# A change to a kernel

A Trainium2 kernel in Tile. Each change is traced through the code before it is run; then its result is given, and at the end why.

## The inputs

From the reference program:

~~~python
D_MODEL = 1024
BATCH = 1
SEQ = 512
DEPTH = 2
MEM_LEN = 256
D_FF = 2816
FFN_RES = 0.5
EPS = 1e-6
MIX_W = D_MODEL
CONV_W = D_MODEL // 4
CONV_LEN = 3
HG_HEAD_DIM = 64
HG_W = 3 * D_MODEL // 8
HG_HEADS = HG_W // HG_HEAD_DIM
HG_EXP_CLIP = 80.0
RW_HEAD_DIM = 64
RW_W = MIX_W - CONV_W - HG_W
RW_HEADS = RW_W // RW_HEAD_DIM
RW_DECAY_RANK = 64
RW_A_RANK = 64
RW_G_RANK = 128
RW_PROJ = 3 * RW_W + RW_DECAY_RANK + RW_A_RANK + RW_G_RANK
RW_SPLITS = (RW_W, 2 * RW_W, 3 * RW_W, 3 * RW_W + RW_DECAY_RANK, 3 * RW_W + RW_DECAY_RANK + RW_A_RANK)
RW_DECAY_SCALE = 0.606531
RW_GN_EPS = 64e-5
CONV_PROJ = 3 * CONV_W
HG_PROJ = 4 * HG_W
IN_W = CONV_PROJ + HG_PROJ + RW_PROJ
CHUNK = 64
XA_HEADS = 4
XA_HEAD_DIM = D_MODEL // XA_HEADS
DEPTH_2 = 1
A_HEADS = 4
A_QK_DIM = 64
A_V_DIM = 2 * A_QK_DIM
B_HEADS = 4
B_HEAD_DIM = 64
DILATED_PATTERNS = ((128, 1), (512, 4), (2048, 16))
DILATED_BLK = 128
C_HEADS = 4
C_HEAD_DIM = 64
IDX_HEADS = 8
IDX_DIM = 64
TOPK_MAX = 256
def setup_inputs(seed=0):
    out = dict(first_inputs(seed))
    for name, value in second_inputs(seed + 1).items():
        if name != "x":
            out[name + "_2"] = value
    return out
def setup_inputs(seed=0):
    import zlib
    import numpy as np
    out = dict(_drawn_inputs(seed))
    spreads = {}
    factors = {'conv_b': 3.071,
     'hgrn_lb_logits': 6.726,
     'hgrn_norm': 4.168,
     'rwkv_k_k': 6.96,
     'rwkv_ln_w': 4.694,
     'xattn_norm': 8.0,
     'mem_norm': 7.561,
     'ffn2_norm': 3.686,
     'lam_q1_2': 5.905,
     'lam_k1_2': 5.002,
     'norm_mem_2': 5.256,
     'norm_memkv_2': 3.691,
     'conv_b_2': 11.724,
     'lam_q2_2': 3.824,
     'lam_k2_2': 3.001}
    for name, (base, spread) in spreads.items():
        noise = np.random.default_rng([zlib.crc32(name.encode()), seed]).standard_normal(out[name].shape)
        drawn = base * np.exp(spread * noise) if base else spread * noise
        out[name] = jnp.asarray(drawn.astype(out[name].dtype))
    for name, factor in factors.items():
        out[name] = (out[name] * factor).astype(out[name].dtype)
    return out
~~~

## The kernel

This version passes the check below. Parts that the changes do not touch are left out, as marked.

~~~python
import math
from contextlib import ExitStack
import numpy as np
import concourse.bass as bass
import concourse.tile as tile
from concourse import mybir
FT = mybir.dt.float32
FR = mybir.dt.float32r
I32 = mybir.dt.int32
AF = mybir.ActivationFunctionType
OP = mybir.AluOpType
AX = mybir.AxisListType
PSUM = bass.MemoryType.PSUM
DRAM = bass.MemoryType.DRAM
S = 512
D = 1024
KD = D // 128
# ... lines 18 to 37 left out
class Cols:
    def __init__(self):
        self.at, self.n = {}, 0
    def add(self, name, n):
        self.at[name] = self.n
        self.n += n
VEC = Cols()
for _l in range(2):
    for _n, _c in (("ffn1_norm", 8), ("mix_norm", 8), ("conv_w", 6), ("conv_b", 2), ("hgrn_norm", 3),
# ... lines 47 to 49 left out
        VEC.add((_n, _l), _c)
for _n, _c in (("final_norm", 8), ("norm_mix_2", 8), ("subln_2", 1), ("norm_mem_2", 8), ("norm_memkv_2", 8),
               ("norm_ffn_2", 8), ("conv_w_2", 132), ("conv_b_2", 44), ("norm_final_2", 8), ("lam", 4)):
    VEC.add((_n, 0), _c)
CST = Cols()
for _n, _c in (("ident", 128), ("ic", 64), ("ones", 1), ("blk2", 2), ("reset", 512), ("smask", 256),
               ("lmask", 384), ("lmaskT", 64), ("causal", 128)):
    CST.add(_n, _c)
def constants():
    p = np.arange(128)
    c = np.zeros((128, CST.n), np.float32)
    def put(name, a):
        c[:, CST.at[name]:CST.at[name] + a.shape[1]] = a
    s, t = (p % 64)[:, None], np.arange(64)[None, :]
    put("ident", np.eye(128))
    put("ic", s == t)
    put("ones", np.ones((128, 1)))
    put("blk2", (p // 64)[:, None] == np.arange(2)[None, :])
    put("reset", np.broadcast_to((np.arange(512) % 64 != 0)[None, :], (128, 512)))
    strict, incl = (s < t) * 1.0, (s <= t) * 1.0
    put("smask", np.concatenate([-strict, incl, -strict, incl], 1))
    def low(r, q, n):
        return ((r // (2 * n) == q // (2 * n)) & (r // n % 2 == 1) & (q // n % 2 == 0)) | (r == q)
    put("lmask", np.concatenate([low(s, t, n) for n in (1, 2, 4, 8, 16, 32)], 1))
    put("lmaskT", low(t, s, 1))
    put("causal", np.where(np.arange(128)[None, :] <= p[:, None], 0.0, NEG))
    hm = np.concatenate([(s // (2 * n) == t // (2 * n)) & (s // n % 2 == 0) & (t // n % 2 == 1)
                         for n in (32, 16, 8, 4, 2, 1)], 1).astype(np.int32)
    dist = 511 - np.arange(640)
    n = np.maximum(dist, 0)
    nf = np.maximum(n, 1).astype(np.float32)
    large = 16 + (np.log(nf / np.float32(16)).astype(np.float32) / np.float32(math.log(128.0))
                  * np.float32(16)).astype(np.int32)
    b = np.where(n < 16, n, np.minimum(large, 31))
    onehot = ((np.arange(32)[:, None] == b[None, :]) & (dist >= 0)[None, :]).astype(np.float32)
    cnt = (dist <= 128) * 1 + ((dist % 4 == 0) & (dist <= 512)) * 1 + (dist % 16 == 0) * 1
    add = np.zeros((12, 640), np.float32)
# ... lines 87 to 99 stand in the diff
    rawp = pool("raw", 3)
# ... lines 101 to 133 stand in the diff
    lmask = [C("lmask", 384)[:, 64 * i:64 * i + 64] for i in range(6)]
    lmaskT = C("lmaskT", 64)
# ... lines 136 to 153 stand in the diff
    def gemm(w, u, act, evict, n=512):
        nk = len(act)
        hi, lo = unit(w, u, nk)
        ps = GP()[:, :n]
        for k, (xh, xl) in enumerate(act):
            c = slice(128 * k, 128 * k + 128)
            P.matmul(ps, lhsT=hi[:, c], rhs=xh, start=(k == 0), stop=False)
            P.matmul(ps, lhsT=hi[:, c], rhs=xl, start=False, stop=False)
            P.matmul(ps, lhsT=lo[:, c], rhs=xh, start=False, stop=(k == nk - 1))
        evict(ps)
    def split(src):
        hi, lo = F(), F()
        A.activation(hi, src, AF.Copy)
        V.tensor_sub(lo, src, hi.bitcast(FT))
        return hi, lo
    def col_sums(src, rhs, w, ntb=4):
        ps = MP()
        for tb in range(ntb):
            P.matmul(ps[:, w * tb:w * tb + w], lhsT=src[:, 128 * tb:128 * tb + 128], rhs=rhs,
                     start=True, stop=True)
        return ps[:, :w * ntb]
    def rows(col, w, ntb=4):
        ps = MP()
        if w == 2:
            wide = T()
            V.tensor_copy(wide.rearrange("p (n e) -> p n e", n=8), bc(col[:, :, None], [128, 8, 64]))
            col = wide
        for tb in range(ntb):
            c = bc(col[:, tb:tb + 1], [128, 128]) if w == 1 else col[:, 128 * tb:128 * tb + 128]
            P.transpose(ps[:, 128 * tb:128 * tb + 128], c, ident)
        return ps[:, :128 * ntb]
    def rstd(ps, n, scale, eps):
        t = SM(n)
        A.activation(t, ps, AF.Sqrt, scale=scale, bias=eps)
        r = SM(n)
        V.reciprocal(r, t)
# ... lines 190 to 199 left out
    def norm_rows():
        return rows(rstd(col_sums(ssq[0], ones, 1), 4, 1.0 / D, epsc[:, 0:1]), 1)
    def norm(gain, l=0):
        rb = norm_rows()
        xs = []
        for j in range(KD):
            t = T()
            V.scalar_tensor_tensor(t, R[j], vc(gain, j, l), rb, op0=OP.mult, op1=OP.mult)
            xs.append(split(t))
        return xs
    for j in range(KD):
        add_sq(j, R[j])
    def add_res(j, ps, scale, last):
        V.scalar_tensor_tensor(R[j], ps, scale, R[j], op0=OP.mult, op1=OP.add)
        if last:
            add_sq(j, R[j])
    def ffn(xn, w_in, w_out, scale, act):
        for th, (k0, n) in enumerate(THIRDS):
            hs = []
            for f in range(k0, k0 + n):
                hs.append(act(f, xn, w_in))
            for j in range(KD):
                gemm(w_out[th], j, hs, lambda ps: add_res(j, ps, scale, th == 2))
    def swiglu(f, xn, w):
        box = {}
        def ev_gate(ps):
            box["g"] = T()
            A.activation(box["g"], ps, AF.Silu)
        def ev_up(ps):
            V.tensor_mul(box["g"], box["g"], ps)
            box["h"] = split(box["g"])
# ... lines 231 to 233 left out
    def conv_glu(f, xn, w):
        box = {}
        def conv(ps, i):
            t = T()
            A.activation(t, ps, AF.Identity, scale=vc("conv_w_2", 88 + i), bias=vc("conv_b_2", i))
            V.scalar_tensor_tensor(t[:, 1:], ps[:, :511], vc("conv_w_2", 44 + i), t[:, 1:], op0=OP.mult, op1=OP.add)
            V.scalar_tensor_tensor(t[:, 2:], ps[:, :510], vc("conv_w_2", i), t[:, 2:], op0=OP.mult, op1=OP.add)
            return t
        def ev_gate(ps):
            box["g"] = conv(ps, f)
            A.activation(box["g"], box["g"], AF.Silu)
        def ev_up(ps):
            t = conv(ps, 22 + f)
            V.tensor_mul(t, t, box["g"])
            box["h"] = split(t)
        gemm(w, 2 * f, xn, ev_gate)
        gemm(w, 2 * f + 1, xn, ev_up)
        return box["h"]
    def mem_kv(mem, gain, l, w):
# ... lines 253 to 259 stand in the diff
            else:
                q = T()
                A.activation(q, t, AF.Square)
                V.tensor_add(s, s, q)
        V.tensor_add(s[:, :256], s[:, :256], s[:, 256:])
        rb = rows(rstd(col_sums(s, ones, 1, 2), 2, 1.0 / D, epsc[:, 0:1]), 1, 2)
        act = []
        for j in range(4):
            t = T()
            for i in range(2):
                c = slice(256 * i, 256 * i + 256)
                V.scalar_tensor_tensor(t[:, c], raw[j][:, c], vc(gain, 2 * j + i, l), rb, op0=OP.mult, op1=OP.mult)
            hi, lo = split(t)
            act += [(hi[:, :256], lo[:, :256]), (hi[:, 256:], lo[:, 256:])]
        ks, vs = [], [[T(), T()], [T(), T()]]
        for j in range(8):
            if j % 2 == 0:
                ks.append(T())
            kd = ks[-1][:, 256 * (j % 2):256 * (j % 2) + 256]
            gemm(w, j, act, lambda ps: A.activation(kd, ps, AF.Copy, scale=1.0 / 16), 256)
        for j in range(8):
# ... lines 281 to 286 left out
            for m in range(2):
                P.transpose(pt[:, 128 * m:128 * m + 128], box["t"][:, 128 * m:128 * m + 128], ident)
# ... lines 289 to 291 left out
    def mem_attn(xn, kv, wq, wo, last=True):
        ks, vs = kv
        os = []
        for h in range(4):
# ... lines 296 to 303 left out
            for tb2 in range(2):
                ps = MP()
                p = T()
                mx = SM(2)
                sm = SM(2)
                rc = SM(2)
                for e in range(2):
                    tb = 2 * tb2 + e
                    for i in range(2):
                        P.matmul(ps[:, 256 * e:256 * e + 256], lhsT=q[i][:, 128 * tb:128 * tb + 128],
# ... lines 314 to 335 left out
        for j in range(KD):
            gemm(wo, j, os, lambda ps: add_res(j, ps, 1.0, last))
    def to_tok(src, dst=None, scale=1.0):
        ps = MP()
        for tb in range(4):
            P.transpose(ps[:, 128 * tb:128 * tb + 128], src(tb), ident)
        if dst is None:
            dst = T()
            A.activation(dst, ps, AF.Copy, scale=scale)
            return dst
        A.activation(dst, ps.rearrange("p (b e) -> p b e", b=4), AF.Copy, scale=scale)
    QUAD = [(hh, cp) for cp in range(2) for hh in range(2)]
    hs_ = lambda h: slice(64 * h, 64 * h + 64)
    def rwkv_pair(i, l, td, sg, r, k, v, wa2, g2):
        pw, pa, pg = MP(), MP(), MP()
        c = slice(128 * i, 128 * i + 128)
        P.matmul(pw, lhsT=wa2[0:64, c], rhs=td[0:64], start=True, stop=True)
        P.matmul(pa, lhsT=wa2[64:128, c], rhs=td[64:128], start=True, stop=True)
        P.matmul(pg, lhsT=g2[:, c], rhs=sg, start=True, stop=True)
        sw, a, g = T(), T(), T()
        A.activation(sw, pw, AF.Sigmoid, bias=vc("rwkv_w0", i, l))
        A.activation(a, pa, AF.Sigmoid, bias=vc("rwkv_a0", i, l))
        A.activation(g, pg, AF.Copy)
        cum = T()
        V.tensor_tensor_scan(cum, reset, sw, 0.0, OP.mult, OP.add)
        c3 = cum.rearrange("p (c t) -> p c t", c=8)
        mid, dl, gl, em = SM(), SM(), SM(), SM()
# ... lines 363 to 365 left out
        V.tensor_sub(c3, c3, bc(mid[:, :, None], [128, 8, 64]))
        A.activation(gl, dl, AF.Exp, scale=-DECAY)
        A.activation(em, mid, AF.Exp, scale=DECAY)
        ep, en = T(), cum
        A.activation(ep, cum, AF.Exp, scale=-DECAY)
        A.activation(en, cum, AF.Exp, scale=DECAY)
        kk = T()
        sq = T()
        A.activation(sq, k, AF.Square, scale=vc("rwkv_k_k", i, l))
        V.tensor_scalar(kk, k, vc("rwkv_k_k", i, l), None, op0=OP.mult)
        n2 = col_sums(sq, blk2, 2)
        nr = SM()
        A.activation(nr, n2, AF.Sqrt)
        V.tensor_scalar(nr, nr, 1e-12, None, op0=OP.max)
        ni = SM()
        V.reciprocal(ni, nr)
# ... lines 382 to 384 left out
        V.scalar_tensor_tensor(k, t, 1.0, k, op0=OP.add, op1=OP.mult)
        rk = t
        V.scalar_tensor_tensor(rk, r, vc("rwkv_r_k", i, l), k, op0=OP.mult, op1=OP.mult)
        bo = SM()
        A.activation(bo, col_sums(rk, blk2, 2), AF.Copy)
        bv = T()
        V.tensor_mul(bv, v, rows(bo, 2))
        b = a
        V.tensor_mul(b, kk, a)
# ... lines 394 to 400 stand in the diff
        V.tensor_mul(a3[:, :, 0], kk3[:, :, 0], em)
        V.tensor_mul(ar[:, 1], r, ep)
        blk = lambda x: (lambda tb: x[:, 128 * tb:128 * tb + 128])
        btok, ktok, vtok = to_tok(blk(b)), to_tok(blk(kt)), to_tok(blk(v))
        wa = [T(), T()]
        wa4 = [x.rearrange("p (b w e) -> p b w e", b=4, w=2) for x in wa]
        ps = MP()
        for tb in range(4):
            P.transpose(ps[:, 128 * tb:128 * tb + 128], ar[:, 0, 128 * tb:128 * tb + 128], ident)
        p4 = ps.rearrange("p (b h e) -> p b h e", b=4, h=2)
        for hh in range(2):
            A.activation(wa4[hh][:, :, 1, :], p4[:, :, hh, :], AF.Copy, scale=-1.0)
        sc = [[T(), T()] for _ in range(2)]
        for q in range(2):
            pq = [MP(), MP()]
            for e in range(2):
                tb = 2 * q + e
                for x, lt in ((0, b), (1, kt)):
                    for hh, cp in QUAD:
                        ch = 2 * tb + cp
                        P.matmul(pq[hh][hs_(cp), 256 * e + 128 * x:256 * e + 128 * x + 128],
                                 lhsT=lt[hs_(hh), 64 * ch:64 * ch + 64],
                                 rhs=ar[hs_(hh), :, 64 * ch:64 * ch + 64], start=True, stop=True)
            for hh in range(2):
                V.tensor_mul(sc[hh][q].rearrange("p (e w) -> p e w", e=2), pq[hh].rearrange("p (e w) -> p e w", e=2),
                             bc(smask[:, None, :], [128, 2, 256]))
# ... lines 427 to 430 left out
        for hh in range(2):
            for q in range(2):
                lt = sc[hh][q].rearrange("p (e w) -> p e w", e=2)[:, :, 0:64]
                G.tensor_add(lt, lt, bc(ic[:, None, :], [128, 2, 64]))
                o = 256 * hh + 128 * q
                V.tensor_mul(Z[:, o:o + 128].rearrange("p (e w) -> p e w", e=2), lt,
                             bc(lmaskT[:, None, :], [128, 2, 64]))
        PR = [(hh, tb) for hh in range(2) for tb in range(4)]
        pc = lambda hh, tb: slice(256 * hh + 64 * tb, 256 * hh + 64 * tb + 64)
        def mm8(lhs, rhs):
            ps = MP()
            for hh, tb in PR:
                for cp in range(2):
                    P.matmul(ps[hs_(cp), pc(hh, tb)], lhsT=lhs(hh, tb)[hs_(cp)], rhs=rhs(hh, tb)[hs_(cp)],
                             start=True, stop=True)
            return ps
        def masked(ps, n):
            x = T()
            V.tensor_mul(x.rearrange("p (b w) -> p b w", b=8), ps.rearrange("p (b w) -> p b w", b=8),
                         bc(lmask[n][:, None, :], [128, 8, 64]))
# ... lines 451 to 455 left out
        at = lambda x: (lambda hh, tb: x[:, pc(hh, tb)])
# ... lines 457 to 507 left out
        py = MP()
# ... lines 509 to 523 left out
        A.activation(mean, col_sums(Y, blk2, 2), AF.Copy, scale=1.0 / 64)
# ... lines 525 to 532 left out
    def hgrn_pair(i, l, q, f, gs, v, lb, omlb):
# ... lines 534 to 548 left out
        def scores(lt, rt, evict):
            pq = [MP(), MP()]
            for tb in range(4):
                for hh, cp in QUAD:
                    c = slice(128 * tb + 64 * cp, 128 * tb + 64 * cp + 64)
                    P.matmul(pq[hh][hs_(cp), 64 * tb:64 * tb + 64], lhsT=lt[hs_(hh), c], rhs=rt[hs_(hh), c],
# ... lines 555 to 558 left out
        scores(k, q, lambda o, p: V.tensor_mul(o, p, bc(ic[:, None, :], [128, 4, 64])))
        for n, h in enumerate((32, 16, 8, 4, 2, 1)):
# ... lines 561 to 564 left out
            V.tensor_sub(v4(e)[:, :, 1, :], v4(b)[:, :, 1, :], bc(ref, [128, nb, h]))
            G.tensor_sub(v4(e)[:, :, 0, :], bc(ref, [128, nb, h]), v4(b)[:, :, 0, :])
            A.activation(e, e, AF.Exp)
            V.tensor_mul(v4(e)[:, :, 1, :], v4(e)[:, :, 1, :], v4(q)[:, :, 1, :])
            V.tensor_mul(v4(e)[:, :, 0, :], v4(e)[:, :, 0, :], v4(k)[:, :, 0, :])
            m = hm[:, 64 * n:64 * n + 64]
            scores(e, e, lambda o, p: V.copy_predicated(o, bc(m[:, None, :], [128, 4, 64]), p))
        tk = lambda x, hh, tb: x[:, 128 * tb + 64 * hh:128 * tb + 64 * hh + 64]
        pn = [MP(), MP()]
        for tb in range(4):
            for hh in range(2):
                for cp in range(2):
                    P.matmul(pn[cp][hs_(hh), 128 * tb:128 * tb + 64], lhsT=tk(ktok, hh, tb)[hs_(cp)],
                             rhs=tk(vtok, hh, tb)[hs_(cp)], start=True, stop=True)
                    P.matmul(pn[cp][hs_(hh), 128 * tb + 64:128 * tb + 128], lhsT=tk(vtok, hh, tb)[hs_(cp)],
# ... lines 580 to 586 left out
        py = MP()
        zc = lambda n: (N if n == 1 else Zs)[:, 0 if n == 1 else 64 * n:64 if n == 1 else 64 * n + 64]
        for n in range(1, 8):
            for hh in range(2):
                P.matmul(py[hs_(hh), 64 * n:64 * n + 64], lhsT=zc(n)[hs_(hh)],
                         rhs=qi[hs_(hh), 64 * n:64 * n + 64], start=True, stop=True)
            if n < 7:
                V.scalar_tensor_tensor(zc(n + 1), zc(n), gl[:, n:n + 1], N[:, 64 * n:64 * n + 64],
                                       op0=OP.mult, op1=OP.add)
        V.tensor_add(o[:, 64:], o[:, 64:], py[:, 64:])
        sq = T()
        A.activation(sq, o, AF.Square)
        rb = rows(rstd(col_sums(sq, blk2, 2), 8, 1.0 / 64, epsc[:, 0:1]), 2)
        V.scalar_tensor_tensor(o, o, vc("hgrn_norm", i, l), rb, op0=OP.mult, op1=OP.mult)
# ... lines 601 to 610 stand in the diff
        def col(evict):
            gemm(w_in, u[0], xn, evict)
            u[0] += 1
        def shifted(m):
            box = {}
            def ev(ps):
                t = T()
                A.activation(t, ps, AF.Copy, scale=omm[:, m:m + 1])
                V.scalar_tensor_tensor(t[:, 1:], ps[:, :511], vc("rwkv_mu", m, l), t[:, 1:], op0=OP.mult, op1=OP.add)
# ... lines 620 to 622 left out
        ys = [None] * KD
        td = shifted(9)
        A.activation(td[0:64], td[0:64], AF.Tanh)
        sg = shifted(10)
        A.activation(sg, sg, AF.Sigmoid)
        for i in range(3):
# ... lines 629 to 631 left out
            ys[5 + i] = rwkv_pair(i, l, td, sg, r, k, v, wa2, g2)
        sm = SM(12)
        lg = [vc("hgrn_lb_logits", 0, m, 3) for m in range(2)]
        V.tensor_max(sm[:, 0:3], lg[0], lg[1])
        e = SM(6)
        for m in range(2):
            V.tensor_sub(e[:, 3 * m:3 * m + 3], lg[m], sm[:, 0:3])
        A.activation(e, e, AF.Exp)
        V.tensor_add(sm[:, 3:6], e[:, 0:3], e[:, 3:6])
        V.reciprocal(sm[:, 6:9], sm[:, 3:6])
        for m in range(2):
            V.tensor_mul(e[:, 3 * m:3 * m + 3], e[:, 3 * m:3 * m + 3], sm[:, 6:9])
        lb, omlb = SM(3), SM(3)
# ... lines 645 to 649 left out
        V.tensor_scalar(lb, lb, 0.0, None, op0=OP.max)
        V.tensor_scalar(omlb, lb, -1.0, 1.0, op0=OP.mult, op1=OP.add)
        for i in range(3):
            box = {}
            def ev_f(ps):
                k, f1, f2, f3, f4 = T(), T(), T(), T(), T()
                A.activation(k, ps, AF.Sigmoid, scale=-1.0)
# ... lines 657 to 660 left out
                V.tensor_scalar(f4, ps, -80.0, 40.0, op0=OP.max, op1=OP.add)
                V.tensor_scalar(f4, f4, 0.0, None, op0=OP.min)
                A.activation(f1, f1, AF.Exp, scale=-1.0)
                A.activation(f1, f1, AF.Ln, bias=1.0)
                V.tensor_sub(f2, f2, f1)
                V.tensor_sub(f2, f2, f4)
                A.activation(f3, f3, AF.Exp, scale=-1.0)
                A.activation(f4, f4, AF.Exp)
                V.scalar_tensor_tensor(f3, f3, lb[:, i:i + 1], f4, op0=OP.mult, op1=OP.add)
                A.activation(f3, f3, AF.Ln)
                V.tensor_add(f2, f2, f3)
                box["f"] = (k, f2)
            def ev_q(ps):
                box["q"] = T()
                A.activation(box["q"], ps, AF.Silu)
# ... lines 676 to 678 left out
            def ev_g(ps):
                box["g"] = T()
                A.activation(box["g"], ps, AF.Silu)
# ... lines 682 to 686 left out
        for i in range(2):
# ... lines 688 to 691 left out
            def ev_x(ps):
                z, t = box["c"], T()
                V.tensor_mul(z, z, ps)
                A.activation(t, z, AF.Identity, scale=vc("conv_w", 4 + i, l), bias=vc("conv_b", i, l))
                V.scalar_tensor_tensor(t[:, 1:], z[:, :511], vc("conv_w", 2 + i, l), t[:, 1:], op0=OP.mult, op1=OP.add)
                V.scalar_tensor_tensor(t[:, 2:], z[:, :510], vc("conv_w", i, l), t[:, 2:], op0=OP.mult, op1=OP.add)
                box["z"] = t
            def ev_b(ps):
                V.tensor_mul(box["z"], box["z"], ps)
                ys[i] = split(box["z"])
            col(ev_c)
            col(ev_x)
            col(ev_b)
# ... lines 705 to 730 stand in the diff
        V.scalar_tensor_tensor(p, ps[:, :w], 0.125, bias[:, off:off + w], op0=OP.mult, op1=OP.add)
        if pen is not None:
            V.tensor_add(p, p, pen)
        mx, sm = SM(1), SM(1)
        V.tensor_reduce(mx, p, AX.X, OP.max, negate=True)
        A.activation(p, p, AF.Exp, bias=mx, accum_out=sm)
        return p, sm
    def qk(q, k, qb, w):
        pq = [MP(), MP()]
        for hh in range(2):
            P.matmul(pq[hh][:, :w], lhsT=q[hs_(hh), 128 * qb:128 * qb + 128], rhs=k[hs_(hh), :w],
                     start=True, stop=True)
        return pq
    def turn(p, qb):
        ps = MP()
        w = 128 * (qb + 1)
        for sb in range(qb + 1):
            P.transpose(ps[:, 128 * sb:128 * sb + 128], p[:, 128 * sb:128 * sb + 128], ident)
# ... lines 749 to 751 left out
    def head_pair(q, k, vtok, bias, pen):
        po = MP()
        for qb in range(4):
# ... lines 755 to 757 left out
            for hh in range(2):
                p, sm = softmax_map(pq[hh], w, bias[hh], 512 - w, pen[qb] if pen else None)
                rc = SM(1)
                V.reciprocal(rc, sm)
                V.tensor_scalar(p, p, rc, None, op0=OP.mult)
                pts.append(turn(p, qb))
            for hh in range(2):
                for sb in range(qb + 1):
                    P.matmul(po[hs_(hh), 128 * qb:128 * qb + 128],
                             lhsT=vtok[:, 128 * sb + 64 * hh:128 * sb + 64 * hh + 64],
                             rhs=pts[hh][:, 128 * sb:128 * sb + 128], start=(sb == 0), stop=(sb == qb))
        return split(po)
    def diff_head(q, k, vtok, bias, lam, sub):
        po = MP()
        for qb in range(4):
            w = 128 * (qb + 1)
            pq = qk(q, k, qb, w)
            p0, s0 = softmax_map(pq[0], w, bias, 512 - w)
            p1, s1 = softmax_map(pq[1], w, bias, 512 - w)
            r0, r1 = SM(1), SM(1)
            V.reciprocal(r0, s0)
            V.reciprocal(r1, s1)
            V.tensor_mul(r1, r1, lam)
# ... lines 781 to 783 left out
            for sb in range(qb + 1):
                P.matmul(po[:, 128 * qb:128 * qb + 128], lhsT=vtok[:, 128 * sb:128 * sb + 128],
# ... lines 786 to 789 left out
        rb = rows(rstd(col_sums(sq, ones, 1), 4, 1.0 / 128, epsc[:, 0:1]), 1)
        V.scalar_tensor_tensor(o, o, sub, rb, op0=OP.mult, op1=OP.mult)
        return split(o)
    def hybrid(xn, w_in, scratch):
# ... lines 794 to 799 left out
            gemm(w_in, u[0], xn, ev)
            u[0] += 1
            return box["t"]
        blk = lambda x: (lambda tb: x[:, 128 * tb:128 * tb + 128])
        ys = [None] * KD
        lp = SM(2)
        V.memset(lp, 0.0)
        for m in range(2):
# ... lines 808 to 814 stand in the diff
        V.tensor_scalar(sub, vc("subln_2"), 1.0 - LAM_INIT, None, op0=OP.mult)
        iq = [col() for _ in range(4)]
        iki = col()
# ... lines 818 to 827 stand in the diff
            w = 128 * (qb + 1)
            acc = T()[:, :w]
            for j in range(4):
                pq = qk(iq[j], ik, qb, w)
                for hh in range(2):
                    t = T()[:, :w]
                    A.activation(t, pq[hh][:, :w], AF.Relu, scale=0.125)
                    sc = iw[:, qb, 2 * j + hh:2 * j + hh + 1]
                    if j == 0 and hh == 0:
                        V.tensor_scalar(acc, t, sc, None, op0=OP.mult)
                    else:
                        V.scalar_tensor_tensor(acc, t, sc, acc, op0=OP.mult, op1=OP.add)
            V.tensor_add(acc[:, w - 128:], acc[:, w - 128:], causal)
            for _ in range(TOPK // 8):
                m8 = SM(8)
# ... lines 843 to 846 left out
            pens.append(pen)
        cq = [col() for _ in range(2)]
        ck = [col() for _ in range(2)]
        cv = [to_tok(blk(col())) for _ in range(2)]
        for h in range(4):
            q, k = col(), col()
            v = to_tok(blk(col()))
            ys[h] = diff_head(q, k, v, load_bias(scratch, h), lam, sub)
        for i in range(2):
            q, k = col(), col()
            v = to_tok(blk(col()))
            ys[4 + i] = head_pair(q, k, v, [load_bias(scratch, 4 + 2 * i + m) for m in range(2)], None)
        for i in range(2):
            ys[6 + i] = head_pair(cq[i], ck[i], cv[i], [load_bias(scratch, 8 + 2 * i + m) for m in range(2)], pens)
# ... lines 861 to 867 stand in the diff
        if upto is not None and step[0] >= upto:
            dump()
            return True
        return False
    def project(ys, w, last=True):
        for j in range(KD):
            gemm(w, j, ys, lambda ps: add_res(j, ps, 1.0, last))
    for l in range(2):
# ... lines 876 to 896 stand in the diff
        add_sq(j, R[j])
    scratch = bias_tables()
    xn = norm("norm_mix_2")
    ys = hybrid(xn, I["hy_in"], scratch)
# ... lines 901 to 920 stand in the diff
        w = np.concatenate([w, np.zeros((k, -n % 128), w.dtype)], 1)
    a = w.reshape(k // 128, 128, -1, 128).transpose(2, 1, 0, 3)
    if blocks is not None:
        a = a[blocks]
    return np.ascontiguousarray(a).reshape(a.shape[0], 128, k)
def _cols(v):
    return np.asarray(v).reshape(-1, 128).T
def layout(inp):
    inp = {k: np.asarray(v) for k, v in inp.items()}
    a = {}
    a["cst"], a["hm"], a["onehot"], a["bias_add"] = constants()
    a["x"] = np.ascontiguousarray(inp["x"][0].T).reshape(KD, 128, S)
    for m, n in (("mem", "mem"), ("mem_2", "mem_2")):
        a[m] = np.ascontiguousarray(
            inp[n][0].T.reshape(4, 2, 128, 256).transpose(0, 2, 1, 3)).reshape(4, 128, 512)
    a["rel_bias"] = np.ascontiguousarray(inp["rel_bias_2"])
    vec = np.zeros((128, VEC.n), np.float32)
    for (n, l), o in VEC.at.items():
        if n == "lam":
            for i, m in enumerate(("lam_q1_2", "lam_k1_2", "lam_q2_2", "lam_k2_2")):
                vec[:64, o + i] = inp[m][0]
            continue
# ... lines 943 to 946 left out
        vec[:, o:o + c.shape[1]] = c
    a["vec"] = vec
    ff = [b for f in range(NFF) for b in (f, NFF + f)]
    for l in range(2):
        for n in ("ffn1", "ffn2"):
            a[f"{n}_in_{l}"] = _pack(inp[f"{n}_w_in"][l], ff)
            for t, (k0, nk) in enumerate(THIRDS):
                a[f"{n}_out{t}_{l}"] = _pack(inp[f"{n}_w_out"][l][128 * k0:128 * (k0 + nk)])
        a[f"mix_in_{l}"] = _pack(inp["w_mix_in"][l], MIX_BLOCKS)
        a[f"mix_out_{l}"] = _pack(inp["w_mix_out"][l])
        a[f"rw_wa2_{l}"] = np.concatenate([inp["rwkv_w2"][l], inp["rwkv_a2"][l]], 0)
        a[f"rw_g2_{l}"] = np.ascontiguousarray(inp["rwkv_g2"][l])
# ... lines 959 to 968 left out
def kernel(**inputs):
    import concourse.bacc as bacc
    from concourse.bass_utils import run_bass_kernel_spmd
    arrays = layout(inputs)
    nc = bacc.Bacc("TRN2", target_bir_lowering=False, num_devices=1)
    aps = {n: nc.dram_tensor(n, v.shape, mybir.dt.from_np(v.dtype), kind="ExternalInput").ap()
           for n, v in arrays.items()}
    out = nc.dram_tensor("out", (KD, 128, S), FT, kind="ExternalOutput").ap()
# ... lines 977 to 980 left out
~~~

## The check

Each version is built for the chip and then run in the instruction-level simulator with its race detector on. The run must end, and the outputs must be finite and agree with the reference within bounds. A version can fail by a data race, a semaphore race, a deadlock, NaN or inf, wrong values, a read of memory that it has not written, or a refusal by the build. The simulator fills memory that was never written with NaN and refuses most reads of bytes that still belong to an earlier tile. Tile gives a tile its slot at its first write; tiles of one tag take their slots in the order in which the code first writes them, while other ready work may be reordered; a deadlock over slots is found when the kernel is built.

## Change 1, to the kernel above

~~~diff
--- before.py
+++ after.py
@@ -87,13 +87,312 @@
     add[4:8] = np.where(cnt > 0, np.log(np.maximum(cnt, 1)), NEG)[None, :]
     add[:, dist < 0] = NEG
     return c, hm, onehot, add
+def _norm(ix, n):
+    a, b, c = ix.indices(n)
+    return max(0, (b - a + c - 1) // c)
+def _groups(side):
+    out, cur = [], None
+    for tok in side.replace("(", " ( ").replace(")", " ) ").split():
+        if tok == "(":
+            cur = []
+        elif tok == ")":
+            out.append(cur)
+            cur = None
+        elif cur is not None:
+            cur.append(tok)
+        else:
+            out.append([tok])
+    return out
+def _shape_of(pat, shape, sizes):
+    left, right = (_groups(x) for x in pat.split("->"))
+    dims = dict(sizes)
+    for g, n in zip(left, shape):
+        known = 1
+        free = None
+        for x in g:
+            if x in dims:
+                known *= dims[x]
+            else:
+                free = x
+        if free is not None:
+            dims[free] = n // known
+    return tuple(math.prod(dims[x] for x in g) for g in right)
+class View:
+    def __init__(self, tile_, shape, ops=()):
+        self.tile, self.shape, self.ops = tile_, tuple(shape), ops
+    def __getitem__(self, ix):
+        ix = ix if isinstance(ix, tuple) else (ix,)
+        shape, d = [], 0
+        for i in ix:
+            if i is None:
+                shape.append(1)
+            elif isinstance(i, slice):
+                shape.append(_norm(i, self.shape[d]))
+                d += 1
+            else:
+                d += 1
+        return View(self.tile, shape + list(self.shape[d:]), self.ops + (("__getitem__", (ix,), {}),))
+    def rearrange(self, pat, **k):
+        return View(self.tile, _shape_of(pat, self.shape, k), self.ops + (("rearrange", (pat,), k),))
+    def to_broadcast(self, shape):
+        return View(self.tile, shape, self.ops + (("to_broadcast", (shape,), {}),))
+    def bitcast(self, dt):
+        return View(self.tile, self.shape, self.ops + (("bitcast", (dt,), {}),))
+    def shift(self, offset, ap):
+        return View(self.tile, [n for _, n in ap], self.ops + (("shift", (offset, ap), {}),))
+    def real(self):
+        x = self.tile.ap
+        for name, a, k in self.ops:
+            if name == "shift":
+                x = bass.AP(tensor=x.tensor, offset=x.offset + a[0], ap=a[1])
+            else:
+                x = getattr(x, name)(*a, **k)
+        return x
+class LazyTile:
+    def __init__(self, pool, shape, dtype, name, tag, key):
+        self.pool, self.shape, self.dtype, self.name, self.tag, self.key = pool, shape, dtype, name, tag, key
+        self.ap = None
+        self.writers, self.readers, self.last = [], [], None
+        self.uses, self.end = 0, 0.0
+class Op:
+    __slots__ = ("i", "eng", "meth", "args", "kw", "cost", "deps", "outs", "allocs", "frees", "n", "ready", "start",
+                 "end", "prio", "table", "made", "tag")
+TABLES = {"Exp": ("exp", "lnexp"), "Tanh": ("exp", "sigmoid", "silu"), "Sigmoid": ("sigmoid",), "Silu": ("silu",),
+          "Sqrt": ("sqrt",), "Ln": ("ln", "lnexp")}
+class Program:
+    LAT = 200.0
+    def __init__(self, nc, slots):
+        self.nc, self.slots = nc, slots
+        self.ops = []
+        self.bias = 0
+    def engine(self, name):
+        prog = self
+        class Engine:
+            def __getattr__(self, meth):
+                return lambda *a, **k: prog.add(name, meth, a, k)
+        return Engine()
+    def tile(self, pool, shape, dtype, name, tag, key):
+        return View(LazyTile(pool, shape, dtype, name, tag, key), shape)
+    def add(self, eng, meth, args, kw):
+        o = Op()
+        o.i, o.eng, o.meth, o.args, o.kw = len(self.ops), eng, meth, args, kw
+        o.prio = o.i + self.bias
+        o.allocs, o.frees, o.outs, o.n, o.ready, o.table = [], [], [], 0, 0.0, None
+        views = [x for x in list(args) + list(kw.values()) if isinstance(x, View)]
+        writes = [x for x in (kw.get("out"), kw.get("accum_out")) if isinstance(x, View)]
+        if "out" not in kw and args and isinstance(args[0], View):
+            writes.append(args[0])
+        deps = {}
+        wt = {id(x.tile) for x in writes}
+        for v in views:
+            t = v.tile
+            if not t.writers and id(t) not in wt:
+                raise ValueError(f"{t.name} is read before it is written ({meth})")
+            for d in t.writers:
+                deps[d.i] = d
+            if id(t) in wt:
+                for d in t.readers:
+                    deps[d.i] = d
+        for x in writes:
+            t = x.tile
+            if t.last is None:
+                o.allocs.append(t)
+        for v in views:
+            t = v.tile
+            t.last = o
+            if id(t) in wt:
+                if t.readers or eng != (t.writers[-1].eng if t.writers else eng):
+                    t.writers, t.readers = [o], []
+                else:
+                    t.writers = [o]
+            else:
+                t.readers.append(o)
+        o.deps = list(deps.values())
+        o.cost = self.cost(o, writes[0] if writes else None, views)
+        if eng == "A" and meth == "activation":
+            o.table = TABLES.get(args[2].name if hasattr(args[2], "name") else str(args[2]).split(".")[-1])
+        self.ops.append(o)
+        return o
+    def cost(self, o, out, views):
+        if out is None:
+            return 100.0
+        n = math.prod(out.shape[1:])
+        psum = any(v.tile.key in ("g", "m") for v in views)
+        if o.eng == "P":
+            rhs = o.kw.get("rhs")
+            if rhs is None:
+                return 64.0
+            n = math.prod(rhs.shape[1:])
+            if rhs.tile.dtype == FR:
+                return max(n, 64) / 2.4 + 3
+            half = rhs.shape[0] <= 64 or out.shape[0] <= 64
+            return 4 * max(n, 64) / 2.4 * (0.5 if half else 1.0)
+        if o.eng == "A":
+            ptr = sum(isinstance(o.kw.get(x), View) for x in ("bias", "scale"))
+            return 60.0 + n * 0.833 + 90 * ptr
+        if o.eng == "V":
+            if o.meth == "reciprocal":
+                return 65 + 6.3 * n
+            fast = o.meth in ("tensor_copy", "tensor_scalar") and not psum
+            if o.meth in ("tensor_reduce", "max"):
+                n = math.prod(views[-1].shape[1:])
+            return 65 + n * (0.53 if fast else 1.05)
+        if o.eng == "G":
+            return 160 + n * 2.1
+        return n * out.shape[0] * 4 / 360.0 if out.tile.key != "dram" else n * out.shape[0] * 4 / 180.0
+    def emit(self):
+        import heapq
+        ops = self.ops
+        users = [[] for _ in ops]
+        for o in ops:
+            o.n = len(o.deps)
+            for d in o.deps:
+                users[d.i].append(o)
+            for v in list(o.args) + list(o.kw.values()):
+                if isinstance(v, View) and v.tile not in o.frees:
+                    o.frees.append(v.tile)
+            for t in o.frees:
+                t.uses += 1
+        engines = sorted({o.eng for o in ops})
+        future = {e: [] for e in engines}
+        avail = {e: [] for e in engines}
+        free_at = {e: 0.0 for e in engines}
+        slots = dict(self.slots)
+        level = {k: np.zeros(len(ops) + 1, np.int32) for k in slots}
+        for o in ops:
+            for t in o.allocs:
+                if t.key in slots:
+                    t.first = o.i
+                    level[t.key][o.i:t.last.i + 1] += 1
+        for k, x in level.items():
+            if x.max() > slots[k]:
+                raise RuntimeError(f"{k}: {x.max()} tiles live at instruction {x.argmax()}")
+        waiting = {k: [] for k in slots}
+        unsafe = []
+        releases = []
+        done = [False] * len(ops)
+        oldest, table, order = 0, None, []
+        def fits(o):
+            need = {}
+            for t in o.allocs:
+                if t.key in slots:
+                    need[t.key] = need.get(t.key, 0) + 1
+            for k, n in need.items():
+                if slots[k] < n:
+                    waiting[k].append(o)
+                    return False
+                if o.i > oldest:
+                    over = np.flatnonzero(level[k][oldest:o.i] + n > self.slots[k])
+                    if len(over):
+                        unsafe.append((oldest + int(over[-1]), k, o))
+                        return False
+            return True
+        def again(o, t):
+            o.ready = max(o.ready, t)
+            heapq.heappush(future[o.eng], (o.ready, o.prio, o.i, o))
+        for o in ops:
+            if o.n == 0:
+                heapq.heappush(future[o.eng], (0.0, o.prio, o.i, o))
+        left = len(ops)
+        while left:
+            best = None
+            for e in engines:
+                while True:
+                    t = free_at[e]
+                    f, a = future[e], avail[e]
+                    while f and f[0][0] <= t:
+                        _, p, i, o = heapq.heappop(f)
+                        heapq.heappush(a, (p, i, o))
+                    if a:
+                        s, o = t, a[0][2]
+                    elif f:
+                        s, o = f[0][0], f[0][3]
+                    else:
+                        o = None
+                    break
+                if o is not None and (best is None or s < best[0]):
+                    best = (s, e)
+            if best is None or (releases and releases[0][0] <= best[0]):
+                if not releases:
+                    raise RuntimeError(f"no order found: {slots}, {oldest} {ops[oldest].eng} {ops[oldest].meth}")
+                r, _, _, t = heapq.heappop(releases)
+                k = t.key
+                slots[k] += 1
+                level[k][oldest:t.last.i + 1] -= 1
+                for o in waiting[k]:
+                    again(o, r)
+                waiting[k] = []
+                for x in unsafe:
+                    if x[1] == k:
+                        again(x[2], r)
+                unsafe = [x for x in unsafe if x[1] != k]
+                continue
+            s, e = best
+            f, a = future[e], avail[e]
+            while f and f[0][0] <= s:
+                _, p, i, o = heapq.heappop(f)
+                heapq.heappush(a, (p, i, o))
+            pick = a[0]
+            if e == "A" and pick[2].table and table not in pick[2].table and s - pick[2].ready < self.patience:
+                for x in sorted(a)[1:24]:
+                    if not x[2].table or table in x[2].table:
+                        pick = x
+                        break
+            if pick is a[0]:
+                heapq.heappop(a)
+            else:
+                a.remove(pick)
+                heapq.heapify(a)
+            o = pick[2]
+            if not fits(o):
+                continue
+            for t in o.allocs:
+                if t.key in slots:
+                    slots[t.key] -= 1
+                    level[t.key][oldest:o.i] += 1
+            cost = o.cost
+            if o.table and table not in o.table:
+                cost += 1283
+                table = o.table[0]
+            o.start = s
+            free_at[e] = s + cost
+            o.end = s + cost + (2000 if e in ("S", "Q") else 0)
+            for t in o.frees:
+                t.uses -= 1
+                t.end = max(t.end, o.end)
+                if t.key in slots and not t.uses:
+                    heapq.heappush(releases, (t.end + self.LAT, o.i, t.name, t))
+            done[o.i] = True
+            while oldest < len(ops) and done[oldest]:
+                oldest += 1
+            ok = [x for x in unsafe if x[0] < oldest]
+            if ok:
+                unsafe = [x for x in unsafe if x[0] >= oldest]
+                for x in ok:
+                    again(x[2], s)
+            order.append(o)
+            left -= 1
+            for u in users[o.i]:
+                u.n -= 1
+                u.ready = max(u.ready, o.end + (0 if u.eng == e and e not in ("S", "Q") else self.LAT))
+                if u.n == 0:
+                    heapq.heappush(future[u.eng], (u.ready, u.prio, u.i, u))
+        self.length = max(o.end for o in ops)
+        eng = {"P": self.nc.tensor, "V": self.nc.vector, "A": self.nc.scalar, "G": self.nc.gpsimd, "S": self.nc.sync,
+               "Q": self.nc.gpsimd}
+        real = lambda x: x.real() if isinstance(x, View) else x
+        for o in order:
+            for t in o.allocs:
+                t.ap = t.pool.tile(list(t.shape), t.dtype, name=t.name, tag=t.tag)
+            o.made = getattr(eng[o.eng], o.meth)(*[real(x) for x in o.args], **{k: real(x) for k, x in o.kw.items()})
+    patience = 3000.0
 def build(tc, I, out, upto=None):
     nc = tc.nc
     ctx = ExitStack()
     with ctx:
-        _build(ctx, tc, nc, I, out, upto)
+        prog = _build(ctx, tc, nc, I, out, upto)
+        prog.emit()
 def _build(ctx, tc, nc, I, out, upto):
-    V, A, G, P = nc.vector, nc.scalar, nc.gpsimd, nc.tensor
     pool = lambda name, bufs, **k: ctx.enter_context(tc.tile_pool(name=name, bufs=bufs, **k))
     con = pool("con", 1)
     resp = pool("res", 1)
@@ -101,33 +400,37 @@
     wp = pool("w", 3)
     tp = pool("t", 66)
     arp = pool("ar", 2)
-    smp = pool("sm", 16)
+    smp = pool("sm", 48)
     gps = pool("gps", 3, space=PSUM)
     mps = pool("mps", 5, space=PSUM)
     dram = pool("dram", 1, space=DRAM)
+    ctx.enter_context(tc.manual_schedule())
+    prog = Program(nc, {"raw": 3, "wh": 3, "wl": 3, "t": 66, "ar": 2, "s": 48, "g": 3, "m": 5})
+    V, A, G, P, SY, Q = (prog.engine(x) for x in "VAGPSQ")
     cnt = [0]
     def nm(s):
         cnt[0] += 1
         return f"{s}{cnt[0]}"
+    def CT(shape, dtype, name, p=None):
+        return prog.tile(p or con, shape, dtype, name, name, "c")
     def T():
-        return tp.tile([128, 512], FT, name=nm("t"), tag="t")
+        return prog.tile(tp, [128, 512], FT, nm("t"), "t", "t")
     def F():
-        return tp.tile([128, 512], FR, name=nm("f"), tag="t")
+        return prog.tile(tp, [128, 512], FR, nm("f"), "t", "t")
     def SM(n=8):
-        t = smp.tile([128, 16], FT, name=nm("s"), tag="s")
-        return t[:, :n]
+        return prog.tile(smp, [128, 16], FT, nm("s"), "s", "s")[:, :n]
     def GP():
-        return gps.tile([128, 512], FT, name=nm("gp"), tag="gp")
+        return prog.tile(gps, [128, 512], FT, nm("gp"), "gp", "g")
     def MP():
-        return mps.tile([128, 512], FT, name=nm("mp"), tag="mp")
+        return prog.tile(mps, [128, 512], FT, nm("mp"), "mp", "m")
     def bc(ap, shape):
         return ap.to_broadcast(shape)
-    cst = con.tile([128, CST.n], FT, name="cst")
-    nc.sync.dma_start(cst, I["cst"])
-    vec = con.tile([128, VEC.n], FT, name="vec")
-    nc.sync.dma_start(vec, I["vec"])
-    hm = con.tile([128, 384], I32, name="hm")
-    nc.sync.dma_start(hm, I["hm"])
+    cst = CT([128, CST.n], FT, "cst")
+    SY.dma_start(cst, I["cst"])
+    vec = CT([128, VEC.n], FT, "vec")
+    SY.dma_start(vec, I["vec"])
+    hm = CT([128, 384], I32, "hm")
+    SY.dma_start(hm, I["hm"])
     C = lambda n, w=None: cst[:, CST.at[n]:CST.at[n] + w]
     ident, ic, ones, blk2 = C("ident", 128), C("ic", 64), C("ones", 1), C("blk2", 2)
     reset, smask, causal = C("reset", 512), C("smask", 256), C("causal", 128)
@@ -136,18 +439,18 @@
     def vc(name, i=0, l=0, n=1):
         o = VEC.at[(name, l)] + i
         return vec[:, o:o + n]
-    epsc = con.tile([128, 2], FT, name="epsc")
+    epsc = CT([128, 2], FT, "epsc")
     V.memset(epsc[:, 0:1], EPS)
     V.memset(epsc[:, 1:2], 64e-5)
-    R = [resp.tile([128, 512], FT, name=f"R{j}") for j in range(KD)]
+    R = [CT([128, 512], FT, f"R{j}", resp) for j in range(KD)]
     for j in range(KD):
-        nc.sync.dma_start(R[j], I["x"][j])
+        SY.dma_start(R[j], I["x"][j])
     def unit(w, u, nk):
         n = nk * 128
-        raw = rawp.tile([128, 1024], FT, name=nm("raw"), tag="raw")
-        nc.sync.dma_start(raw[:, :n], w[u])
-        hi = wp.tile([128, 1024], FR, name=nm("wh"), tag="wh")
-        lo = wp.tile([128, 1024], FR, name=nm("wl"), tag="wl")
+        raw = prog.tile(rawp, [128, 1024], FT, nm("raw"), "raw", "raw")
+        SY.dma_start(raw[:, :n], w[u])
+        hi = prog.tile(wp, [128, 1024], FR, nm("wh"), "wh", "wh")
+        lo = prog.tile(wp, [128, 1024], FR, nm("wl"), "wl", "wl")
         A.activation(hi[:, :n], raw[:, :n], AF.Copy)
         V.tensor_sub(lo[:, :n], raw[:, :n], hi[:, :n].bitcast(FT))
         return hi, lo
@@ -253,7 +556,7 @@
         raw, s = [], T()
         for j in range(4):
             t = T()
-            nc.sync.dma_start(t, mem[j])
+            SY.dma_start(t, mem[j])
             raw.append(t)
             if j == 0:
                 A.activation(s, t, AF.Square)
@@ -394,7 +697,7 @@
         V.tensor_mul(b, b, en)
         kt = k
         V.tensor_mul(kt, k, en)
-        ar = arp.tile([128, 2, 512], FT, name=nm("ar"), tag="ar")
+        ar = prog.tile(arp, [128, 2, 512], FT, nm("ar"), "ar", "ar")
         kk3, ep3 = (x.rearrange("p (c t) -> p c t", c=8) for x in (kk, ep))
         a3, q3 = (ar[:, x].rearrange("p (c t) -> p c t", c=8) for x in range(2))
         V.tensor_mul(a3[:, :, 1:], kk3[:, :, 1:], ep3[:, :, :63])
@@ -601,10 +904,10 @@
         V.tensor_mul(o, o, gs)
         return split(o)
     def mixer(l, xn, w_in, w_out):
-        wa2 = con.tile([128, 384], FT, name=f"wa2_{l}", tag="wa2")
-        nc.sync.dma_start(wa2, I[f"rw_wa2_{l}"])
-        g2 = con.tile([128, 384], FT, name=f"g2_{l}", tag="g2")
-        nc.sync.dma_start(g2, I[f"rw_g2_{l}"])
+        wa2 = T()[:, :384]
+        SY.dma_start(wa2, I[f"rw_wa2_{l}"])
+        g2 = T()[:, :384]
+        SY.dma_start(g2, I[f"rw_g2_{l}"])
         omm = SM(11)
         V.tensor_scalar(omm, vc("rwkv_mu", 0, l, 11), -1.0, 1.0, op0=OP.mult, op1=OP.add)
         u = [0]
@@ -705,26 +1008,25 @@
         return ys
     def bias_tables():
         oh = [T()[:32], T()[:32]]
-        nc.sync.dma_start(oh[0], I["onehot"][:, 0:512])
-        nc.sync.dma_start(oh[1][:, :128], I["onehot"][:, 512:640])
+        SY.dma_start(oh[0], I["onehot"][:, 0:512])
+        SY.dma_start(oh[1][:, :128], I["onehot"][:, 512:640])
         ad = [T()[:12], T()[:12]]
-        nc.sync.dma_start(ad[0], I["bias_add"][:, 0:512])
-        nc.sync.dma_start(ad[1][:, :128], I["bias_add"][:, 512:640])
+        SY.dma_start(ad[0], I["bias_add"][:, 0:512])
+        SY.dma_start(ad[1][:, :128], I["bias_add"][:, 512:640])
         tab = SM(12)[:32]
-        nc.sync.dma_start(tab, I["rel_bias"])
-        scratch = dram.tile([12, 640], FT, name="bias_rows")
+        SY.dma_start(tab, I["rel_bias"])
+        scratch = prog.tile(dram, [12, 640], FT, "bias_rows", "bias_rows", "dram")
         for m, w in ((0, 512), (1, 128)):
             ps = MP()
             P.matmul(ps[:12, :w], lhsT=tab, rhs=oh[m][:, :w], start=True, stop=True)
             V.tensor_add(ad[m][:, :w], ad[m][:, :w], ps[:12, :w])
-            nc.sync.dma_start(scratch[:, 512 * m:512 * m + w], ad[m][:, :w])
-        wide = dram.tile([12, 128, 640], FT, name="bias_wide")
-        nc.sync.dma_start(wide, bc(scratch[:, None, :], [12, 128, 640]))
+            SY.dma_start(scratch[:, 512 * m:512 * m + w], ad[m][:, :w])
+        wide = prog.tile(dram, [12, 128, 640], FT, "bias_wide", "bias_wide", "dram")
+        SY.dma_start(wide, bc(scratch[:, None, :], [12, 128, 640]))
         return wide
     def load_bias(scratch, h):
         t = T()
-        m = scratch[h]
-        nc.sync.dma_start(t, bass.AP(tensor=m.tensor, offset=m.offset + 127, ap=[[639, 128], [1, 512]]))
+        SY.dma_start(t, scratch[h].shift(127, [[639, 128], [1, 512]]))
         return t
     def softmax_map(ps, w, bias, off, pen=None):
         p = T()[:, :w]
@@ -808,7 +1110,7 @@
             V.tensor_mul(lp[0:64, m:m + 1], vc("lam", 2 * m)[0:64], vc("lam", 2 * m + 1)[0:64])
         ps = MP()
         P.matmul(ps[:, 0:2], lhsT=bc(ones, [128, 128]), rhs=lp, start=True, stop=True)
-        le, lam, sub = SM(2), con.tile([128, 1], FT, name="lam"), con.tile([128, 1], FT, name="sub")
+        le, lam, sub = SM(2), CT([128, 1], FT, "lam"), CT([128, 1], FT, "sub")
         A.activation(le, ps[:, 0:2], AF.Exp)
         V.tensor_sub(lam, le[:, 0:1], le[:, 1:2])
         V.tensor_scalar(lam, lam, LAM_INIT, None, op0=OP.add)
@@ -818,10 +1120,10 @@
         ps = MP()
         for tb in range(4):
             P.transpose(ps[:, 128 * tb:128 * tb + 128], iki[:, 128 * tb:128 * tb + 128], ident)
-        iw = con.tile([128, 4, 8], FT, name="iw")
+        iw = CT([128, 4, 8], FT, "iw")
         A.activation(iw, ps.rearrange("p (b c) -> p b c", b=4)[:, :, 64:72], AF.Copy, scale=8.0 ** -0.5)
         ik = T()
-        nc.sync.dma_start(ik[64:128], iki[0:64])
+        SY.dma_start(ik[64:128], iki[0:64])
         V.tensor_copy(ik[0:64], iki[0:64])
         pens = [None]
         for qb in range(1, 4):
@@ -861,7 +1163,7 @@
         return ys
     def dump():
         for j in range(KD):
-            nc.sync.dma_start(out[j], R[j])
+            SY.dma_start(out[j], R[j])
     step = [0]
     def stop():
         step[0] += 1
@@ -876,21 +1178,21 @@
         xn = norm("ffn1_norm", l)
         ffn(xn, I[f"ffn1_in_{l}"], [I[f"ffn1_out{t}_{l}"] for t in range(3)], 0.5, swiglu)
         if stop():
-            return
+            return prog
         xn = norm("mix_norm", l)
         ys = mixer(l, xn, I[f"mix_in_{l}"], None)
         kv = mem_kv(I["mem"], "mem_norm", l, I[f"xa_kv_{l}"])
         project(ys, I[f"mix_out_{l}"])
         if stop():
-            return
+            return prog
         xn = norm("xattn_norm", l)
         mem_attn(xn, kv, I[f"xa_q_{l}"], I[f"xa_o_{l}"])
         if stop():
-            return
+            return prog
         xn = norm("ffn2_norm", l)
         ffn(xn, I[f"ffn2_in_{l}"], [I[f"ffn2_out{t}_{l}"] for t in range(3)], 0.5, swiglu)
         if stop():
-            return
+            return prog
     rb = norm_rows()
     for j in range(KD):
         V.scalar_tensor_tensor(R[j], R[j], vc("final_norm", j), rb, op0=OP.mult, op1=OP.mult)
@@ -901,20 +1203,21 @@
     kv = mem_kv(I["mem_2"], "norm_memkv_2", 0, I["m_kv"])
     project(ys, I["hy_out"])
     if stop():
-        return
+        return prog
     xn = norm("norm_mem_2")
     mem_attn(xn, kv, I["m_q"], I["m_o"])
     if stop():
-        return
+        return prog
     xn = norm("norm_ffn_2")
     ffn(xn, I["up"], [I[f"down{t}"] for t in range(3)], 1.0, conv_glu)
     if stop():
-        return
+        return prog
     rb = norm_rows()
     for j in range(KD):
         t = T()
         V.scalar_tensor_tensor(t, R[j], vc("norm_final_2", j), rb, op0=OP.mult, op1=OP.mult)
-        nc.sync.dma_start(out[j], t)
+        SY.dma_start(out[j], t)
+    return prog
 def _pack(w, blocks=None):
     k, n = w.shape
     if n % 128:
~~~

### Trace

1. Hunks in order. New helpers `_norm`, `_groups`, `_shape_of`, then `View`, `LazyTile`, `Op`, `Program`. `build` now records through `_build` and calls `prog.emit()`. Pool `sm` goes from 16 to 48 bufs, and `tc.manual_schedule()` is entered. T, F, SM, GP, MP, `raw`, `wh`, `wl`, `ar` and the constants become lazy tiles. DMAs go through `SY`. `wa2` and `g2` move from `con` to tag "t". `load_bias` uses `.shift`. Every return yields `prog`. No arithmetic line changes.

2. Are data dependences kept? In `add`, every view's tile contributes its `t.writers`, and a written tile also contributes its `t.readers`. Both write branches end with `writers = [o]`; the one that leaves `readers` alone runs only when it is empty. For one gemm bank: matmul 0 is the writer, matmul 1 depends on 0, and so on to the last, then `evict` depends on the last. A later write to that tile depends on the reader. Whole-tile tracking is coarser than the byte ranges, so RAW, WAR and WAW all hold.

3. Are all writes recognised? `writes` takes `out`, `accum_out` and a View in `args[0]`. Printed calls put the destination first: `V.copy_predicated(o, ...)`, `P.transpose(ps..., c, ident)`, `V.tensor_tensor_scan(cum, ...)`. `A.activation(p, p, AF.Exp, bias=mx, accum_out=sm)` writes p and sm, and sm is allocated there. Final `SY.dma_start(out[j], t)` has a DRAM AP first, so writes is empty, cost returns 100, and t is a reader: right. Positional scalars such as `sc` from `iw` and `vc(...)` are in `args`, hence tracked. The match lines in 843 to 846 are left out and remain unseen.

4. Do shapes come out right? "p (n e) -> p n e" with n=8 on [128,512]: left groups [p],[n,e]; e = 512//8 = 64; result (128,8,64). "p (b h e)" with b=4, h=2 gives e=64. `ar[:, 0, 128*tb:...]` drops one dim to (128,128). `mid[:, :, None]` gives (128,8,1). These shapes feed only cost estimates and later slicing bounds; `real()` replays the same methods on the actual tile.

5. `scratch[h].shift(127, [[639,128],[1,512]])`: the replay indexes wide by h and then builds `bass.AP` at offset h*81920+127. Row 127 ends at 127+639*127+511 = 81791, below 81920. The tensor and offset are those of the old line, and the read depends on the broadcast DMA through the `wide` tile, which depends on both scratch writes.

6. Late binding: `lambda ps: add_res(j, ps, ...)` and the `box` closures run inside `gemm` while recording, so j, m and kd hold their loop values. Nothing in emission re-evaluates them; Views and numbers are stored, not the closures.

7. Slot allocation, key "m" with 5 slots. A scheduled allocation does `slots -= 1`; a release is pushed only when `t.uses` reaches 0, after every user has entered `order`. So at emission each `pool.tile` call comes after all accesses of enough earlier tiles. Live tiles in `order` never exceed the pool's bufs; the dictionary matches the pools: raw 3, wh and wl 3, t 66, ar 2, s 48, g 3, m 5. Each key maps to one tag, and F shares "t" with T in both the pool and the count. A waiting instruction therefore depends only on instructions earlier in the order: no slot cycle, provided slots come from a free pool.

8. Could `emit` itself stall? Take `oldest` = x. Every held tile either awaits release, or is counted in `level[x]`: naturally when first ≤ x ≤ last, or by `level[t.key][oldest:o.i] += 1` when taken early. An early taker must pass `level[k][oldest:o.i] + n <= slots`. The initial maximum is also checked. So x finds a slot, now or after a pending release, and `waiting` is requeued there. An `unsafe` op is retried once `x[0] < oldest`; since its index is below o.i, it is requeued before it becomes oldest and unready. On release, `level[oldest:last+1] -= 1` removes both contributions, or an empty range. Progress holds.

9. Does the static check `x.max() > slots[k]` fire? For "t" at the rwkv pair: xn 16, td and sg 2, wa2 and g2 2, earlier ys up to 4, r, k, v 3, plus internals. Named internals (sw, a, g, cum, ep, kk, sq, t, bv, wide, btok, ktok, vtok, wa 2, sc 4, Z, Y and solver tiles) are some 25 to 30. That is near 57 as an upper figure. At the FFN: xn 16, hs about 16 and a few. At the hybrid end: xn 16, c tiles 6, pens 3, ys up to 14, q, k, v, two biases, two p, pts: about 50. Left-out lines 457 to 507 bound the first figure only by estimate. For "m", head_pair holds po and either pq 2 or one of pq and a turn bank: 3. rwkv holds 3 at its start. The two added T tiles end with the last rwkv pair.

10. PSUM groups under reordering. The Trainium skill's PSUM page says `first_mm` clears bits across the bank and quadrants, so order inside one bank matters. Step 2's writer chain keeps recorded order within each tile, and tiles do not share banks. In `head_pair`, `po` column groups close (`stop=(sb == qb)`) one after another as recorded. Interleaving happens only between different tiles. Row tiles: `pq[hh]` receives only row half hh; `py[hs_(hh)]` halves are different quadrants.

11. Space: `sm` grows by 32*64 = 2048 bytes; `con` loses wa2 and g2, 2*1536 = 3072 bytes. Net is 1024 bytes less. PSUM is still 3+5 = 8 banks.

12. First-write cover: `wa2 = T()[:, :384]` is written across 384 columns and read at slices up to 384. `ik` gets both halves before qk, by chained writes. `epsc`, `R`, `lam`, `sub` and `iw` are allocated at their first write, and readers depend on it. `lp` is memset before its partial multiply. The guard raising "is read before it is written" covers gaps at tile level, except where the instruction that reads the tile also writes it.

13. Heap ties: entries carry unique `o.i` before `o`, and releases carry unique names, so no Op or LazyTile is compared. `Op.__slots__` has every attribute that is set. `patience` is a class attribute defined after the method, available at the call.

14. Builder surface: `manual_schedule` is entered after the pools on the same ExitStack, and `emit` runs inside `with ctx`. Its behaviour is not printed; semaphores still come from Tile's dependence tracking on the real instructions, since the change adds none.

15. Weighing: no fault is found. The riskiest new access is an early-scheduled tile taking a reused slot; it closes on `heapq.heappush(releases, ...)` only when `not t.uses`. Residual risks are the unseen peak of "t" in left-out solver lines, and the manual schedule. Forecast: the version should pass.

Verdict before the run: it passes the check (chance of passing: 83 in 100).

### Result

The version passed the check.

## Why change 1 passed

A near version deadlocked:

~~~text
DeadlockException: Deadlock detected!
Tile raw940_5290 (needed by I-5291, InstDMACopy from kernel.py::382) is waiting for a slot of tag 'raw' of pool 'raw' (bufs=3); all of that tag's slots are held by raw878_4317, raw883_4506, raw931_4682.
Tile gp819_5034 (needed by I-5035, InstMatmult from kernel.py::382) is waiting for a slot of tag 'gp' of pool 'gps' (bufs=3); all of that tag's slots are held by gp800_4062, gp809_4283, gp814_4475.
If the tiles on a line above must be live at the same time, raise bufs= for their tag or give some of them another tag.
  line 1275, in kernel: with tile.TileContext(nc) as tc:
~~~

From that version to this one:

~~~diff
--- before.py
+++ after.py
@@ -154,4 +154,5 @@
         self.ap = None
         self.writers, self.readers, self.last = [], [], None
+        self.uses, self.end = 0, 0.0
 class Op:
     __slots__ = ("i", "eng", "meth", "args", "kw", "cost", "deps", "outs", "allocs", "frees", "n", "ready", "start",
@@ -249,6 +250,8 @@
                 users[d.i].append(o)
             for v in list(o.args) + list(o.kw.values()):
-                if isinstance(v, View) and v.tile.last is o and v.tile not in o.frees:
+                if isinstance(v, View) and v.tile not in o.frees:
                     o.frees.append(v.tile)
+            for t in o.frees:
+                t.uses += 1
         engines = sorted({o.eng for o in ops})
         future = {e: [] for e in engines}
@@ -313,5 +316,5 @@
                 if not releases:
                     raise RuntimeError(f"no order found: {slots}, {oldest} {ops[oldest].eng} {ops[oldest].meth}")
-                r, _, t = heapq.heappop(releases)
+                r, _, _, t = heapq.heappop(releases)
                 k = t.key
                 slots[k] += 1
@@ -356,6 +359,8 @@
             o.end = s + cost + (2000 if e in ("S", "Q") else 0)
             for t in o.frees:
-                if t.key in slots:
-                    heapq.heappush(releases, (o.end + self.LAT, id(t), t))
+                t.uses -= 1
+                t.end = max(t.end, o.end)
+                if t.key in slots and not t.uses:
+                    heapq.heappush(releases, (t.end + self.LAT, o.i, t.name, t))
             done[o.i] = True
             while oldest < len(ops) and done[oldest]:
~~~

The likeliest break was a slot counted free while a user of its tile was still unplaced. Each tile's `t.uses` counts the distinct instructions that touch it; `if t.key in slots and not t.uses` pushes the release only after all have entered `order`, at `t.end + self.LAT`, where `t.end` is the latest end among them.

The near version released on `v.tile.last is o`. That names the last recorded user, but engines are reordered, so an earlier-recorded reader on another engine may be placed later. The emitted order could then first-write a fourth tile before an access to one of three holders. Tile holds each slot until all accessors finish, and under `tc.manual_schedule()` each engine keeps the emitted order, so the build found a cycle: `gp819_5034` waits on three `gp` holders, `raw940_5290` on three `raw` holders.

The message does not name the late readers. The `gp` line is the likely origin: in `ev_f`, `A.activation(k, ps, AF.Sigmoid, scale=-1.0)` and `V.tensor_scalar(f4, ps, -80.0, 40.0, ...)` read one bank with no printed dependence between them. `raw` is likely secondary, because its last reader, `V.tensor_sub(lo...)`, reads `hi` and so follows the copy by `A`. The deciding rule, release after all accessors, is Tile's release rule; the message shows only which tiles hold the slots, and the count is in the code.

On a chip. No chip run of this version is shown, and a pass in the simulator leaves that open.

The trace in hindsight. Step 7 decided it: it states the release condition and draws the right consequence, that no emitted first write precedes the accesses that free its slot. Step 15 names the same line as what closes the riskiest access.

Step 9 is false in "At the hybrid end: xn 16 ... ys up to 14": the last loop calls `head_pair(cq[i], ck[i], cv[i], ...)` with no `col()`, so `xn` is no longer read there, and separate q, k, v are not live either. The figure overstates the peak, so its direction is safe.

Step 9 also rested on an estimate over left-out lines 457 to 507; the pass settles that the `x.max() > slots[k]` check did not fire. Step 14 left `manual_schedule` open; the pass settles that it builds and runs in the simulator.

To carry over. When a kernel schedules its own instructions across engines and models pool slots, check that a slot is returned after every user of its tile is placed, not after the user recorded last.
